# A change to a kernel

A Trainium2 kernel in raw Bass. Each change is traced through the code before it is run; then its result is given, and at the end why.

## The inputs

From the reference program:

~~~python
D_MODEL = 1024
BATCH = 1
SEQ = 1024
DEPTH = 1
N_MIXERS = 2
RMS_EPS = 1e-6
DN_HEAD_DIM = 128
DN_HEADS = D_MODEL // DN_HEAD_DIM
DN_WIDTH = DN_HEADS * DN_HEAD_DIM
DN_CONV = 4
DN_CHUNK = 64
DN_IN = 4 * DN_WIDTH + 2 * DN_HEADS
SWA_HEAD_DIM = 64
SWA_HEADS = D_MODEL // SWA_HEAD_DIM
SWA_KV_HEADS = SWA_HEADS // 8
SWA_GROUP = SWA_HEADS // SWA_KV_HEADS
SWA_QKV = (SWA_HEADS + 2 * SWA_KV_HEADS) * SWA_HEAD_DIM
WINDOW = 128
SWA_BLOCK = WINDOW
NUM_BUCKETS = 32
MAX_DISTANCE = 128
D_FF = 4 * D_MODEL
N_DN_LAYERS = (DEPTH + N_MIXERS - 1) // N_MIXERS
N_SWA_LAYERS = DEPTH // N_MIXERS
CTX_LEN = 256
GRID_W = 64
ATT_HEADS = 8
ATT_KV_HEADS = 2
ATT_GROUP = ATT_HEADS // ATT_KV_HEADS
ATT_HEAD_DIM = 64
ATT_WIDTH = ATT_HEADS * ATT_HEAD_DIM
ATT_KV_WIDTH = ATT_KV_HEADS * ATT_HEAD_DIM
AXIS_DIM = ATT_HEAD_DIM // 2
ROPE_THETA = 10000.0
Q_BLOCK = 128
HG_HEADS = 4
HG_HEAD_DIM = 128
HG_WIDTH = HG_HEADS * HG_HEAD_DIM
MIX_WIDTH = ATT_WIDTH + HG_WIDTH
CHUNK = 64
def setup_inputs(seed=0):
    out = dict(first_inputs(seed))
    for name, value in second_inputs(seed + 1).items():
        if name != "x":
            out[name + "_2"] = value
    return out
def setup_inputs(seed=0):
    import zlib
    import numpy as np
    out = dict(_drawn_inputs(seed))
    spreads = {}
    factors = {'norm_mix': 2.803,
     'norm_mlp': 3.233,
     'norm_final': 2.931,
     'dn_norm_w': 4.665,
     'ctx_2': 8.0,
     'c_ctx_2': 4.302,
     'b_mod_2': 2.704,
     'g_norm1_2': 8.0,
     'g_q_2': 8.0,
     'g_k_2': 8.0,
     'lb_raw_2': 8.0,
     'g_hg_2': 8.0,
     'g_norm2_2': 8.0,
     'g_final_2': 2.732}
    for name, (base, spread) in spreads.items():
        noise = np.random.default_rng([zlib.crc32(name.encode()), seed]).standard_normal(out[name].shape)
        drawn = base * np.exp(spread * noise) if base else spread * noise
        out[name] = __import__('jax').numpy.asarray(drawn.astype(out[name].dtype))
    for name, factor in factors.items():
        out[name] = (out[name] * factor).astype(out[name].dtype)
    return out
~~~

## The kernel

This version passes the check below. Parts that the changes do not touch are left out, as marked.

~~~python
from contextlib import ExitStack
import numpy as np
import concourse.bass as bass
import concourse.mybir as mybir
F32 = mybir.dt.float32
F32R = mybir.dt.float32r
U32 = mybir.dt.uint32
ALU = mybir.AluOpType
ACT = mybir.ActivationFunctionType
AX = mybir.AxisListType
D = 1024
T = 1024
TC = 256
TA = T + TC
KT = 8
H1 = 8
# ... lines 17 to 22 left out
def _par(name, n, at=[0]):
# ... lines 24 to 41 left out
    def up(self, *event):
        self.n += self.step
        assert not event or event not in self.table, event
        self.table[event] = self.n
        return self.sem, self.step
    def at(self, *event):
        return self.sem, self.step if self.known is None else self.known[event]
# ... lines 49 to 69 left out
def mlp_plan(n_ff, ring, group=4):
    plan, done = [], 0
# ... lines 72 to 81 left out
def unit_list():
# ... lines 83 to 101 left out
    units += [("w_out", m, 1024) for m in range(8)]
    return units
UNITS = unit_list()
UNIT = {(name, i): j for j, (name, i, cols) in enumerate(UNITS)}
def mix_steps(on):
    on.mix_tile(0)
    yield None
    on.mix_tile(1)
    yield None
    yield None
    for k in range(KT - 1):
        if 0 < k < KT - 2:
            on.mix_tile(k + 1)
        for part in range(2):
# ... lines 116 to 127 stand in the diff
        j = 4 * h + which
        self.on.unit(j)
        for k in range(KT):
            self.on.piece(j, k, 0)
# ... lines 132 to 134 left out
        self.on.done(j, h, which)
        if which == 3:
            self.ready.add((h, 3))
        else:
            self.taps += [(h, which, t) for t in range(5)]
    def projections(self):
        for h in range(1, H1):
            while self.head < h - 1:
                yield "idle"
            for which in range(4):
# ... lines 145 to 158 stand in the diff
            if step is self:
                self.steps = None
            elif step == "idle":
                return
    def until(self, h, which):
        while (h, which) not in self.ready:
            self.fill()
    def finish(self):
        while self.steps is not None or self.taps:
            self.fill()
class GlaSide:
    def __init__(self, on, steps):
        self.on = on
        self.stage = -1
        self.ready, self.done = set(), set()
        self.steps = steps(self)
# ... lines 175 to 189 left out
        for _ in range(n):
# ... lines 191 to 231 left out
def piece_steps(k, part, ctx):
    n = 3 if ctx else 2
    if 0 < k < KT - 1:
        steps = [(j, i) for i in range(3) for j in range(n)]
    else:
        steps = [(j, i) for j in range(n) for i in range(3)]
# ... lines 238 to 243 left out
class Wide:
    def __init__(self, j0, n_ff, blocks):
        self.j0, self.blocks, self.na = j0, blocks, n_ff
# ... lines 247 to 254 left out
        self.steps = [(v, i) for v in range(2) for i in range(4)] + [(v, i) for v in range(2, n - 2) for i in range(7)]
# ... lines 256 to 271 left out
    def which(self, s, i):
# ... lines 273 to 316 left out
class Kernel:
    def __init__(self, nc, a, out, scratch, known):
        self.nc, self.a, self.out, self.scratch, self.known = nc, a, out, scratch, known
# ... lines 320 to 329 left out
        at, n = PAR[name]
# ... lines 331 to 333 left out
    def put(self, at, shape, dt=F32):
# ... lines 335 to 366 left out
    def memory(self):
# ... lines 368 to 378 left out
        self.b_hi, self.b_lo = (sb([128, KT, T], F32R) for _ in range(2))
# ... lines 380 to 423 left out
        with second:
            with ExitStack() as at:
# ... lines 426 to 442 left out
                a, b, c = (self.raw[(UNIT["win", 14] + i) % RAW] for i in range(3))
                self.prob = [a[:, 0:512], a[:, 512:1024], b[:, 0:512]]
                self.vraw = [c[:, 0:512], c[:, 512:1024], b[:, 512:768]]
            with ExitStack() as gl:
                self.iv = [sb([128, 10, 128], ctx=gl) for _ in range(2)]
                self.B = {n: sb([128, T], ctx=gl) for n in ("hq", "g", "at", "sf", "sb", "sq")}
                self.B |= {n: sb([128, TA], ctx=gl) for n in ("ff0", "ff1", "fb0", "fb1")}
                self.B |= {n: sb([128, TA], ctx=gl) for n in ("kf", "kb")}
                self.qbf, self.kfb = sb([128, 2, T], ctx=gl), sb([128, T], ctx=gl)
                self.B |= {"qb": self.qbf[:, 0, :], "qf": self.qbf[:, 1, :]}
                self.masks = sb([128, 7 * 128], ctx=gl)
                self.small = sb([128, 32], ctx=gl)
                self.s0 = [sb([128, 128], ctx=gl) for _ in range(2)]
# ... lines 456 to 463 stand in the diff
        self.maskl = new("masks_loaded", 16)
        self.xl = [new(f"x{k}_loaded", 16) for k in range(KT)]
        self.wl = [new(f"weights{i}_loaded", 16) for i in range(RAW)]
        self.wlx = new("weights_extra_loaded", 16)
        self.rdl = [new(f"weights_rider{i}_loaded", 16) for i in range(2)]
        self.rtl = new("inner_rider_loaded", 16)
        self.hst = [new(f"inner{i}_stored", 16) for i in range(3)]
        self.tl = [new(f"inner{i}_loaded", 16) for i in range(RING_T)]
        self.wh, self.ww = new("weights_high"), new("weights_low")
        self.gm = new("product_done")
        four = lambda stage: [new(f"{stage}_{e}") for e in ("pe", "act", "dve", "pool")]
        self.n1, self.dn, self.mm1, self.b2 = four("norm1"), four("delta"), four("mlp1"), four("norm2")
# ... lines 476 to 482 stand in the diff
        self.attst = [new(f"attention{i}_stored", 16) for i in range(4)]
        self.glast, self.outst = new("gla_stored", 16), new("out_stored", 16)
        self.n_w = dict.fromkeys("SVD", 0)
    def sp_weights(self, e, upto):
# ... lines 487 to 497 left out
    def act_weights(self, e, upto):
        while self.n_w["S"] < min(upto, len(UNITS)):
            j = self.n_w["S"]
            cols = UNITS[j][2]
            e.wait_ge(*self.wl[j % RAW].at(j))
            if j >= SPL:
                e.wait_ge(*self.gm.at(j - SPL))
            e.activation(self.whi[j % SPL][:, 0:cols], self.raw[j % RAW][:, 0:cols], ACT.Copy).then_inc(*self.wh.up(j))
            self.n_w["S"] += 1
    def dve_weights(self, e, upto):
        while self.n_w["V"] < min(upto, len(UNITS)):
            j = self.n_w["V"]
            cols = UNITS[j][2]
            e.wait_ge(*self.wh.at(j))
            e.tensor_tensor(self.wlo[j % SPL][:, 0:cols], self.raw[j % RAW][:, 0:cols],
                            self.whi[j % SPL][:, 0:cols].bitcast(F32), ALU.subtract).then_inc(*self.ww.up(j))
            self.n_w["V"] += 1
    def gemm_piece(self, e, ps, j, k, part, hi, lo, w0=0, first=True, last=True):
# ... lines 516 to 536 left out
    def pe_start(self, e):
        P, A, V, G = self.n1
        S = self.psl[3]
        for k in range(KT + 1):
# ... lines 541 to 546 left out
            if k < KT:
# ... lines 548 to 552 left out
                if k == KT - 1:
                    ins.then_inc(*self.gm.up(0))
# ... lines 555 to 564 left out
            if k:
# ... lines 566 to 571 left out
                else:
                    ins.then_inc(*self.gm.up(1))
        self.pe_first(e)
    def pe_first(self, e):
        P, A, V, G = self.dn
        S = self.psl[3]
        ident = self.con("ident")
        flat = lambda ap: ap.rearrange("p a b -> p (a b)")
# ... lines 580 to 583 left out
        for k in range(KT + 1):
            for j in (2, 3):
                i = k - j + 2
                if 0 <= i < KT:
# ... lines 588 to 594 left out
                    if i == KT - 1:
                        ins.then_inc(*self.gm.up(j))
            if k == 3:
                e.wait_ge(*V.at("g4"))
                e.matmul(S[:, 512:576], self.con("triu"), flat(self.g1), start=True, stop=True).then_inc(*P.up("gc"))
            if k == 4:
                e.wait_ge(*V.at("gcum"))
                e.matmul(S[:, 0:64], self.con("sel"), flat(self.gcum), start=True, stop=True).then_inc(*P.up("gs"))
                e.transpose(S[0:64, 640:768], flat(self.gcum), ident).then_inc(*P.up("gr"))
    def act_start(self, e):
        P, A, V, G = self.n1
# ... lines 606 to 628 left out
    def act_first(self, e):
        P, A, V, G = self.dn
        S = self.psl[3]
        bt, gt = self.d["x0"], self.d_gt
        on = ActDelta(self, e)
        def tile(k):
            e.wait_ge(*(self.n1[0].at("k", k) if k < KT - 1 else self.gm.at(1)))
            e.wait_ge(*self.n1[2].at("z", k))
            e.activation(self.b_hi[:, k, :], self.d_nz[k % 3], ACT.Copy).then_inc(*self.n1[1].up("h", k))
# ... lines 638 to 654 left out
        on.tap(0, 0, 0)
# ... lines 656 to 658 left out
        e.activation(self.egc, self.gcum, ACT.Exp).then_inc(*A.up("egc"))
        e.wait_ge(*P.at("gs"))
        e.activation(self.gl.rearrange("p a b -> p (a b)"), S[:, 0:64], ACT.Exp).then_inc(*A.up("gl"))
        e.wait_ge(*P.at("gr"))
# ... lines 663 to 676 stand in the diff
    def dve_start(self, e):
        P, A, V, G = self.n1
        for b in self.d_pad:
            e.memset(b[:, 0:3], 0.0).then_inc(*V.up("pad", b is self.d_pad[1]))
        e.wait_ge(*A.at("wba"))
        e.tensor_tensor(self.d_wc[:, :, 16:32], self.par("wba").rearrange("p (k c) -> p k c", c=16),
                        self.d_wc[:, :, 0:16].bitcast(F32), ALU.subtract).then_inc(*V.up("wba"))
        for k in range(KT):
            e.wait_ge(*A.at("h0", k))
            e.scalar_tensor_tensor(out=self.b_lo[:, k, :], in0=self.d_x[:, k, :], scalar=self.par("norm_mix")[:, k:k + 1],
                                   in1=self.b_hi[:, k, :].bitcast(F32), op0=ALU.mult,
                                   op1=ALU.subtract).then_inc(*V.up("l0", k))
# ... lines 689 to 697 left out
    def dve_first(self, e):
        P, A, V, G = self.dn
        S, gt = self.psl[3], self.d_gt
        flat = lambda ap: ap.rearrange("p a b -> p (a b)")
        t1, t2, t3 = self.g1, self.g2, self.g3
        on = DveDelta(self, e)
# ... lines 704 to 715 left out
        e.tensor_tensor(self.b_lo[:, 0, :], self.d_nz[0], self.b_hi[:, 0, :].bitcast(F32),
                        ALU.subtract).then_inc(*self.n1[2].up("l", 0))
# ... lines 718 to 746 left out
        e.tensor_copy(flat(self.gcum), S[:, 512:576]).then_inc(*V.up("gcum"))
        tile(7)
        on.tap(0, 0, 1)
        on.tap(0, 0, 2)
# ... lines 751 to 765 stand in the diff
        for k in range(1, KT - 1):
            e.wait_ge(*A.at("sq", k))
            if k > 1:
                e.wait_ge(*G.at("acc", k - 1))
            e.tensor_tensor(self.d_acc, self.d_sq[0] if k == 1 else self.d_acc, self.d_sq[k % 2],
                            ALU.add).then_inc(*G.up("acc", k))
        for k in range(1, KT):
            e.wait_ge(*A.at("h", k))
            e.tensor_tensor(self.b_lo[:, k, :], self.d_nz[k % 3], self.b_hi[:, k, :].bitcast(F32),
                            ALU.subtract).then_inc(*G.up("l", k))
    def sp_delta(self, e):
        P, A, V, G = self.dn
# ... lines 778 to 783 stand in the diff
        e.wait_ge(*self.rowst.at("rows"))
        row(0, 0, self.d["dt"], self.dtl)
        row(0, 1, self.d["eg"], self.egl)
        for h in range(H1):
            self.sp_weights(e, 4 * h + 9)
            if h + 1 < H1:
                e.wait_ge(*V.at("lt", h, 1))
                row(h + 1, 0, self.d["dt"], self.dtl)
# ... lines 792 to 801 stand in the diff
        P, A, V, G = self.dn
# ... lines 803 to 814 stand in the diff
                if step is self:
# ... lines 816 to 825 stand in the diff
        ns = range(4 * f, 4 * f + 4)
        D0, D1 = self.psl[2], self.psl[3]
        q, k, v = self.d_set[h % 2]
        d, ident = self.d, self.con("ident")
# ... lines 830 to 908 left out
    def pe_delta_rest(self, e, h, side):
        P, A, V, G = self.dn
# ... lines 911 to 914 left out
        def turn(f):
# ... lines 916 to 919 left out
        for n in range(8):
# ... lines 921 to 944 left out
            if n < 7:
                side.fill(1 if h < H1 - 1 else 0)
        side.fill(6)
        turn(1)
        side.fill(3)
    def act_delta(self, e):
        P, A, V, G = self.dn
# ... lines 952 to 957 stand in the diff
        side.finish()
        for f in range(2):
            self.act_mix_last(e, self.mm1, "dn_out", f, V.at("of", H1 - 1, f))
        for s in self.dn:
            e.wait_ge(*s.end())
    def act_decay(self, e, h):
        P, A, V, G = self.dn
        e.wait_ge(*G.at("dd", h))
        e.activation(self.d["dt"], self.d["dt"], ACT.Exp).then_inc(*A.up("dt", h))
    def act_delta_half(self, e, h, f, side):
        P, A, V, G = self.dn
# ... lines 969 to 1019 left out
        e.activation(self.d_set[h % 2][1][:, hs], D1[:, hs], ACT.Copy, scale=-1.0).then_inc(*A.up("wt", h, f))
        yield
    def act_delta_rest(self, e, h, side):
        P, A, V, G = self.dn
# ... lines 1024 to 1032 left out
        for n in range(8):
# ... lines 1034 to 1036 left out
            if n < 7:
                side.fill(1 if h < H1 - 1 else 0)
            if n == 1 and h + 1 < H1:
                self.act_decay(e, h + 1)
            if n == 3:
                square(0)
            if n == 4:
# ... lines 1044 to 1049 stand in the diff
        P, A, V, G = self.dn
# ... lines 1051 to 1056 stand in the diff
        side.finish()
        for f in range(2):
            self.dve_mix_last(e, self.mm1, "dn_out", f)
        for s in self.dn:
            e.wait_ge(*s.end())
    def dve_delta_half(self, e, h, f, side):
        P, A, V, G = self.dn
# ... lines 1064 to 1071 left out
        e.tensor_tensor(d["at"][:, hs], D0[:, hs], d["dt"][:, hs], ALU.mult).then_inc(*V.up("at", h, f))
# ... lines 1073 to 1125 left out
        P, A, V, G = self.dn
# ... lines 1127 to 1180 left out
    def pool_delta(self, e):
        P, A, V, G = self.dn
# ... lines 1183 to 1195 left out
        def decay(h):
            d3 = d["dt"].rearrange("p (n m) -> p n m", n=8)
            e.wait_ge(*self.dtl.at(h))
            e.tensor_tensor(d3, d3, self.gcum[:, :, h][:, :, None].broadcast_to([128, 8, 128]), ALU.subtract).then_inc(*G.up())
# ... lines 1200 to 1206 left out
        for h in range(H1):
# ... lines 1208 to 1213 left out
            for lv in range(2, 7):
# ... lines 1215 to 1226 left out
                if lv in (4, 5):
                    f = lv - 4
                    hs = slice(512 * f, 512 * f + 512)
                    q = self.d_set[h % 2][0]
                    e.wait_ge(*P.at("qtr", h, f))
                    e.wait_ge(*self.egl.at(h))
                    e.tensor_tensor(q[:, hs], q[:, hs], d["eg"][:, hs], ALU.mult).then_inc(*G.up("qd", h, f))
            if h + 1 < H1:
                decay(h + 1)
# ... lines 1236 to 1241 stand in the diff
        return self.z[0] if u[1] == 5 else self.iv[(u[1] - 10) % 2].rearrange("p a b -> p (a b)")
    def sp_mix(self, e, sig, name, free):
        for k in range(KT - 1):
            for sem in free(k):
# ... lines 1246 to 1271 stand in the diff
        e.wait_ge(*made)
        e.activation(self.b_hi[:, KT - 1, c], self.heads[name][1][:, c], ACT.Copy).then_inc(*sig[1].up("ph", KT - 1, half))
    def dve_mix_last(self, e, sig, name, half):
        c = slice(512 * half, 512 * half + 512)
        e.wait_ge(*sig[1].at("ph", KT - 1, half))
        e.tensor_tensor(self.b_lo[:, KT - 1, c], self.heads[name][1][:, c], self.b_hi[:, KT - 1, c].bitcast(F32),
                        ALU.subtract).then_inc(*sig[2].up("pl", KT - 1, half))
    def sp_project(self, e, m, sig, name, xsrc):
        j0 = UNIT[name, 0]
        e.wait_ge(*sig[2].at("pl", KT - 1, 1))
# ... lines 1282 to 1287 left out
    def pe_project(self, e, m, sig, name, free):
        P, A, V, G = sig
        j0 = UNIT[name, 0]
        if name == "w_out":
            rows(e, self.psl[3], self.st[:, 32:40], self.con("ident")).then_inc(*P.up("rf"))
        for half in range(2):
            c = slice(512 * half, 512 * half + 512)
            e.wait_ge(*V.at("pl", KT - 1, half))
            for i in range(2):
# ... lines 1297 to 1299 left out
                if half:
                    ins.then_inc(*self.gm.up(j0 + i))
        for i in range(2, KT):
# ... lines 1303 to 1309 left out
            ins.then_inc(*self.gm.up(j0 + i))
    def pe_stat(self, e, m, sig, tag):
        P, A, V, G = sig
# ... lines 1313 to 1324 left out
        P, A, V, G = sig
# ... lines 1326 to 1331 left out
        P, A, V, G = sig
# ... lines 1333 to 1337 left out
        P, A, V, G = sig
# ... lines 1339 to 1345 left out
        P, A, V, G = sig
# ... lines 1347 to 1351 left out
        P, A, V, G = sig
# ... lines 1353 to 1356 left out
        P, A, V, G = sig
# ... lines 1358 to 1362 left out
    def act_project(self, e, m, sig, name):
        P, A, V, G = sig
        j0 = UNIT[name, 0]
# ... lines 1366 to 1375 left out
        e.wait_ge(*self.gm.at(j0 + KT - 1))
# ... lines 1377 to 1381 left out
    def dve_plain(self, e, m, sig, k):
        e.wait_ge(*sig[1].at("h", k))
        e.scalar_tensor_tensor(out=self.b_lo[:, k, :], in0=m["x"][:, k, :], scalar=self.par("norm_mlp")[:, k:k + 1],
                               in1=self.b_hi[:, k, :].bitcast(F32), op0=ALU.mult, op1=ALU.subtract).then_inc(*sig[2].up("l", k))
    def dve_project(self, e, m, sig, name):
        P, A, V, G = sig
        j0 = UNIT[name, 0]
        for i in range(KT):
# ... lines 1390 to 1396 left out
            e.wait_ge(*self.gm.at(j0 + i))
            e.tensor_tensor(x, x, ps, ALU.add).then_inc(*V.up("add", i))
# ... lines 1399 to 1413 left out
    def sp_mlp(self, e, sig, n_ff, ring, up, down, beside=None):
# ... lines 1415 to 1430 left out
    def pe_mlp(self, e, m, sig, n_ff, ring, up, down, beside=None):
        P, A, V, G = sig
        gated = up == "gu"
        slots = self.mlp_slots(n_ff, ring, gated)
        j0 = UNIT[up, 0]
# ... lines 1436 to 1439 left out
        if gated:
# ... lines 1441 to 1449 left out
            for k in range(1, KT):
                e.wait_ge(*V.at("l", k))
                for part in range(2):
                    for i in range(2):
                        ins = self.gemm_piece(e, self.psl[i], j0 + i, k, part, self.b_hi, self.b_lo)
                        if k == KT - 1 and part == 1:
                            ins.then_inc(*self.gm.up(j0 + i))
        else:
            for i in range(2):
# ... lines 1459 to 1464 left out
                ins.then_inc(*self.gm.up(j0 + i))
# ... lines 1466 to 1479 left out
        for kind, f, n in mlp_plan(n_ff, ring):
            if kind == "up":
                if f >= (1 if gated else 2):
                    for _ in range(2 if gated else 1):
# ... lines 1484 to 1488 left out
                        ins.then_inc(*self.gm.up(j))
# ... lines 1490 to 1494 left out
            for i in range(8):
# ... lines 1496 to 1508 left out
                if i % 2:
                    ins.then_inc(*self.gm.up(j))
                    j += 1
                else:
                    ins.then_inc(*self.gm.up("even", j))
# ... lines 1514 to 1520 left out
    def act_mlp(self, e, m, sig, n_ff, ring, up, down, shift=None, beside=None):
        P, A, V, G = sig
        gated = up == "gu"
        j0 = UNIT[up, 0]
# ... lines 1525 to 1530 left out
        else:
            for f, c in enumerate(HALVES):
                e.wait_ge(*V.at("z", 0, f))
                e.activation(self.b_hi[:, 0, c], m["sq"][0][:, c], ACT.Identity, bias=shift[:, 0:1]).then_inc(*A.up("h", 0, f))
            for k in range(1, KT):
                e.wait_ge(*V.at("z", k))
                e.activation(self.b_hi[:, k, :], m["sq"][k % 2], ACT.Identity, bias=shift[:, k:k + 1]).then_inc(*A.up("h", k))
# ... lines 1538 to 1540 left out
        for kind, f, n in mlp_plan(n_ff, ring):
            if kind == "up":
# ... lines 1543 to 1553 left out
                if gated:
                    e.wait_ge(*self.gm.at(ja))
# ... lines 1556 to 1567 left out
                if f >= ring:
                    e.wait_ge(*self.gm.at(last_unit[group[f - ring]]))
# ... lines 1570 to 1603 left out
        P, A, V, G = sig
# ... lines 1605 to 1624 left out
    def dve_mlp(self, e, m, sig, n_ff, ring, up, down, wcol, shift=None, gate=None, beside=None):
        P, A, V, G = sig
        gated = up == "gu"
        j0 = UNIT[up, 0]
# ... lines 1629 to 1638 left out
        before = {}
        for kind, f, n in mlp_plan(n_ff, ring):
            if kind == "up":
# ... lines 1642 to 1652 left out
                if gated:
                    e.wait_ge(*A.at("act", f))
                    e.wait_ge(*self.gm.at(ja + 1))
                    e.tensor_tensor(b, b, self.psl[self.slot_of(n_ff, ring, gated, f, True)], ALU.mult).then_inc(*V.up("mul", f))
                else:
                    e.wait_ge(*self.gm.at(ja))
# ... lines 1659 to 1664 left out
                e.tensor_tensor(m["ulo"][:, r, :], b, m["uhi"][:, r, :].bitcast(F32), ALU.subtract).then_inc(*V.up("ul", f))
                if beside:
                    next(beside, None)
            else:
                for i in range(8):
                    if i % 2 == 0:
                        self.dve_weights(e, j + 3)
                        j += 1
                        e.wait_ge(*self.gm.at("even", j - 1))
                    else:
                        e.wait_ge(*self.gm.at(j - 1))
# ... lines 1676 to 1689 left out
        V = self.mm1[2]
# ... lines 1691 to 1702 left out
        P, A, V, G = self.mm1
# ... lines 1704 to 1715 left out
        for _ in range(7):
# ... lines 1717 to 1720 left out
        for _ in range(4):
# ... lines 1722 to 1725 left out
        P, A, V, G = self.mm1
# ... lines 1727 to 1740 left out
        for _ in range(5):
# ... lines 1742 to 1746 left out
        for _ in range(2):
# ... lines 1748 to 1754 left out
        P, A, V, G = self.mm1
# ... lines 1756 to 1807 left out
        for _ in range(8):
# ... lines 1809 to 1812 left out
        for _ in range(2):
# ... lines 1814 to 1836 left out
        P, A, V, G = self.b2
        ident = self.con("ident")
        j4, j0 = UNIT["win", 4], UNIT["win", 0]
# ... lines 1840 to 1859 left out
        P, A, V, G = self.b2
# ... lines 1861 to 1878 left out
        P, A, V, G = self.b2
# ... lines 1880 to 1905 left out
        side = GlaSide(on, attention_projections)
# ... lines 1907 to 1931 left out
        P, A, V, G = self.aq
# ... lines 1933 to 1954 left out
        side = PeSide(self, e, self.aq)
        side.free = [("ev", ("win", 4), 0), ("ev", ("win", 4), 0), ("ev", ("win", 0), 0)]
        self.qkv_order(side, lambda n, side: self.pe_qkv_chain(e, n, side))
    def pe_qkv_chain(self, e, n, side):
        P, A, V, G = self.aq
# ... lines 1960 to 1989 left out
        P, A, V, G = self.aq
# ... lines 1991 to 2000 left out
        P, A, V, G = self.aq
# ... lines 2002 to 2035 left out
        P, A, V, G = self.aq
# ... lines 2037 to 2077 left out
        P, A, V, G = self.aq
# ... lines 2079 to 2096 left out
        P, A, V, G = self.at
# ... lines 2098 to 2110 left out
    def pe_attend(self, e):
        P, A, V, G = self.at
# ... lines 2113 to 2133 left out
        def turn(i):
# ... lines 2135 to 2174 left out
        P, A, V, G = self.at
# ... lines 2176 to 2197 left out
        P, A, V, G = self.at
# ... lines 2199 to 2257 left out
        P, A, V, G = self.at
# ... lines 2259 to 2279 left out
        part, blocks, (step, two), inner = one.ap
# ... lines 2281 to 2286 left out
        V = self.gs[2]
        self.after_attend(e)
        e.dma_start(self.masks, self.a["masks"]).then_inc(*self.maskl.up("gla"))
        j0 = UNIT["win", 14]
# ... lines 2291 to 2301 left out
    def pe_gla(self, e):
        P, A, V, G = self.gs
        side = self.gla_side(PeSide(self, e, self.gs))
        D0, D1 = self.psl[2], self.psl[3]
        B, ident = self.B, self.con("ident")
# ... lines 2307 to 2371 left out
        P, A, V, G = self.gs
        i = u[1] - 6
        part, h = i // 4, i % 4
# ... lines 2375 to 2378 left out
        if part in (2, 3):
# ... lines 2380 to 2395 left out
    def act_gla(self, e):
        P, A, V, G = self.gs
        side = self.gla_side(ActSide(self, e, self.gs, self.gla_into))
        D0, D1 = self.psl[2], self.psl[3]
        B, small = self.B, self.small
# ... lines 2401 to 2435 left out
        P, A, V, G = self.gs
# ... lines 2437 to 2462 left out
        e.tensor_tensor(qv[:, :, a], qv[:, :, a], fq, ALU.mult).then_inc(*sig.up("up", h, lv))
# ... lines 2464 to 2466 left out
    def dve_gla(self, e):
        P, A, V, G = self.gs
        side = self.gla_side(DveSide(self, e))
        D0, D1 = self.psl[2], self.psl[3]
        B, small, s0 = self.B, self.small, self.s0
# ... lines 2472 to 2543 left out
                e.tensor_tensor(o[:, c], o[:, c], D0[:, c], ALU.mult).then_inc(*V.up("on", h, i))
# ... lines 2545 to 2551 left out
    def pool_gla(self, e):
        P, A, V, G = self.gs
        B = self.B
# ... lines 2555 to 2590 left out
    def sp_wide(self, e, w):
        P, A, V, G = self.mm2
# ... lines 2593 to 2615 left out
        for s, (v, i) in enumerate(w.steps):
# ... lines 2617 to 2642 left out
            for n in range(7 * len(w.blocks)):
                if w.t_free(n) == (v, i):
# ... lines 2645 to 2649 left out
                    e.dma_start(w.t_slot(n).bitcast(F32),
                                self.scratch[3][product, :, w.place[pairs[0]]:w.place[pairs[0]] + len(pairs), :]).then_inc(*self.tl[n % RING_T].up(n))
    def pe_wide(self, e, w):
        P, A, V, G = self.mm2
# ... lines 2654 to 2741 left out
    def act_wide_high(self, e, w, s):
        P, A, V, G = self.mm2
# ... lines 2744 to 2746 left out
        if s < 6:
            e.wait_ge(*self.gm.at(w.j0 - SPL + s // 2))
        else:
            e.wait_ge(*P.at("st", *w.steps[s - 6]))
# ... lines 2751 to 2756 left out
    def dve_wide_low(self, e, w, s):
        P, A, V, G = self.mm2
# ... lines 2759 to 2762 left out
        e.tensor_tensor(lo, w.weight(*w.steps[s]), hi.bitcast(F32), ALU.subtract).then_inc(*V.up("wlo", s))
    def act_wide(self, e, w):
        P, A, V, G = self.mm2
# ... lines 2766 to 2862 left out
    def dve_wide(self, e, w):
        P, A, V, G = self.mm2
        jw = UNIT["w_out", 0]
        mod = self.mod
        e.tensor_tensor(self.st[:, 40:44], mod[:, 28:32, 0], mod[:, 24:28, 0], ALU.subtract).then_inc(*V.up("shift"))
        for i in range(KT):
            if i:
                self.dve_weights(e, jw + i + 3)
            e.wait_ge(*self.xl[i].at("w_out"))
# ... lines 2872 to 2879 left out
            e.wait_ge(*self.gm.at(jw + i))
# ... lines 2881 to 2894 left out
        def plain(k, f):
            b = self.wide_plain(w, k, f)
            e.wait_ge(*A.at("xh", k, f))
            e.scalar_tensor_tensor(out=b[:, 512:1024], in0=self.x2[:, k, HALVES[f]], scalar=mod[:, 24 + k, 0:1],
                                   in1=b[:, 0:512].bitcast(F32), op0=ALU.add, op1=ALU.subtract).then_inc(*V.up("xs", k, f))
# ... lines 2900 to 2919 left out
        for k in range(4):
            t = self.wide_raw(1, k)
            e.tensor_tensor(t, self.x2[:, k, 512:1024], t, ALU.subtract).then_inc(*V.up("xr", 1, k))
# ... lines 2923 to 2941 left out
        for s in range(8, len(w.steps)):
# ... lines 2943 to 2950 left out
            if piece:
# ... lines 2952 to 2954 left out
                e.tensor_tensor(b[:, 512:1024], w.source(p, PIECES7[n]), b[:, 0:512].bitcast(F32),
                                ALU.subtract).then_inc(*V.up("tlo", p, n))
    def dve_wide_add(self, e, w, t, i):
        P, A, V, G = self.mm2
# ... lines 2959 to 2971 left out
        P, A, V, G = self.mm2
# ... lines 2973 to 2988 left out
            e.tensor_tensor(out, kept, bank, ALU.add).then_inc(*V.up("add" + name, v))
# ... lines 2990 to 2995 left out
    def pool_wide(self, e, w):
        P, A, V, G = self.mm2
# ... lines 2998 to 3003 left out
        def s3(v):
            e.tensor_tensor(w.quad(v, "21"), w.quad(v, "11"), w.quad(v, "21"), ALU.subtract).then_inc(*G.up("S3", v))
        def s2(v):
            e.wait_ge(*V.at("wlo", w.index[v, 1]))
            e.tensor_tensor(w.weight(v, 2), w.weight(v, 1), w.quad(v, "11"), ALU.subtract).then_inc(*G.up("S2", v))
        def s4(v):
            e.wait_ge(*V.at("wlo", w.index[v, 2]))
            e.tensor_tensor(w.weight(v, 3), w.quad(v, "12"), w.weight(v, 2), ALU.subtract).then_inc(*G.up("S4", v))
# ... lines 3012 to 3019 left out
        for k in range(4):
            e.wait_ge(*V.at("xr", 1, k))
            e.tensor_tensor(z(k, 1), z(k + 4, 1), z(k, 1), ALU.subtract).then_inc(*G.up("xr", 4, k))
# ... lines 3023 to 3025 left out
        for k in range(4):
            e.wait_ge(*V.at("xl", 1, k))
            e.tensor_tensor(t(k), z(k + 4, 1), t(k), ALU.subtract).then_inc(*G.up("xr", 2, k))
        s2(2)
        s4(2)
        for k in range(4):
            e.wait_ge(*V.at("xl", 2, k))
            e.tensor_tensor(t(k), z(k + 4, 0), t(k), ALU.subtract).then_inc(*G.up("xr", 6, k))
        def hidden(p):
# ... lines 3035 to 3038 left out
            e.tensor_tensor(tq[0], u["12"], u["11"], ALU.subtract).then_inc(*G.up("t", p, 1))
            e.tensor_tensor(tq[2], u["22"], u["12"], ALU.subtract).then_inc(*G.up("t", p, 4))
            e.wait_ge(*G.at("t", p, 1))
            e.tensor_tensor(tq[1], u["22"], tq[0], ALU.subtract).then_inc(*G.up("t", p, 2))
            e.wait_ge(*G.at("t", p, 2))
            e.tensor_tensor(tq[3], u["21"], tq[1], ALU.subtract).then_inc(*G.up("t", p, 6))
# ... lines 3045 to 3069 left out
        V = self.mm2[2]
# ... lines 3071 to 3077 left out
        P, A, V, G = self.mm2
# ... lines 3079 to 3082 left out
        P, A, V, G = self.mm2
# ... lines 3084 to 3087 left out
        P, A, V, G = self.mm2
# ... lines 3089 to 3146 left out
    def pool_program(self, e):
# ... lines 3148 to 3150 left out
        for k in range(1, KT):
            e.wait_ge(*self.mm1[1].at("sq", "c", k))
            if k > 1:
                e.wait_ge(*self.mm1[3].at("acc", "c", k - 1))
            e.tensor_tensor(self.c_acc, self.c_sq[0] if k == 1 else self.c_acc, self.c_sq[k % 2],
                            ALU.add).then_inc(*self.mm1[3].up("acc", "c", k))
        self.pool_stat2(e, self.m1, self.mm1)
# ... lines 3158 to 3164 left out
            block.tensor(self.tensor_program)
            block.vector(self.vector_program)
            block.scalar(self.scalar_program)
            block.gpsimd(self.pool_program)
        self.ctx.close()
# ... lines 3170 to 3175 stand in the diff
        if k == 0 and part == 0:
            self.e.wait_ge(*self.k.dn[1].at("ev", 4 * H1 - 2 + i))
        self.k.pe_mix(self.e, self.k.mm1, "dn_out", i, k, part)
    def unit(self, j):
        self.e.wait_ge(*self.k.ww.at(j))
        if j >= 2:
            self.e.wait_ge(*self.k.dn[1].at("ev", j - 2))
    def piece(self, j, k, part):
# ... lines 3184 to 3189 stand in the diff
        pass
# ... lines 3191 to 3196 stand in the diff
        pass
    def unit(self, j):
        self.k.act_weights(self.e, j + 3)
    def piece(self, j, k, part):
        pass
    def done(self, j, h, which):
        k, e = self.k, self.e
        P, A, V, G = k.dn
        e.wait_ge(*k.gm.at(j))
        if which == 3:
            if h >= 2:
                e.wait_ge(*V.at("of", h - 2, 1))
            e.activation(k.d_z[h % 2], k.psl[j % 2], ACT.Silu).then_inc(*A.up("ev", j))
            return
        c = 3 * h + which
        e.wait_ge(*(V.at("tap", c - 2, 3) if c >= 2 else k.n1[2].at("pad", True)))
        e.activation(k.d_pad[c % 2][:, 3:T + 3], k.psl[j % 2], ACT.Copy).then_inc(*A.up("ev", j))
    def tap(self, h, which, t):
        k, e = self.k, self.e
        P, A, V, G = k.dn
        c = 3 * h + which
        dst = k.d_set[h % 2][which]
        if t == 0:
            cw = k.par("conv")[:, (which * 8 + h) * 4:(which * 8 + h) * 4 + 4]
            e.wait_ge(*(V.at("scale", which) if c < 2 else A.at("ev", 4 * h + which)))
            if h >= 2:
                e.wait_ge(*(P.at("o", h - 2, 7) if which < 2 else k.odl[h % 2].at(h - 2)))
            e.activation(dst, k.d_pad[c % 2][:, 0:T], ACT.Copy, scale=cw[:, 0:1]).then_inc(*A.up("tap", c))
        elif t == 4:
            e.wait_ge(*V.at("tap", c, 3))
            e.activation(dst, dst, ACT.Silu).then_inc(*A.up("silu", h, which))
# ... lines 3228 to 3233 stand in the diff
        pass
    def unit(self, j):
        self.k.dve_weights(self.e, j + 3)
    def piece(self, j, k, part):
        pass
    def done(self, j, h, which):
        pass
    def tap(self, h, which, t):
        k, e = self.k, self.e
        P, A, V, G = k.dn
        c = 3 * h + which
        dst = k.d_set[h % 2][which]
        if 1 <= t <= 3:
            cw = k.par("conv")[:, (which * 8 + h) * 4:(which * 8 + h) * 4 + 4]
            e.wait_ge(*(A.at("tap", c) if t == 1 else V.at("tap", c, t - 1)))
            e.scalar_tensor_tensor(out=dst, in0=k.d_pad[c % 2][:, t:t + T], scalar=cw[:, t:t + 1], in1=dst,
                                   op0=ALU.mult, op1=ALU.add).then_inc(*V.up("tap", c, t))
class SpSide:
# ... lines 3252 to 3258 left out
    def turn(self, u, j):
# ... lines 3260 to 3262 left out
class PeSide:
    def __init__(self, k, e, sig):
        self.k, self.e, self.sig = k, e, sig
        self.free = [None, None, None]
        self.bank = [k.ps[:, 0:512], k.ps[:, 512:1024], k.ps[:, 1024:1024 + TC]]
    def mix_tile(self, k):
        pass
    def mix_piece(self, i, k, part):
        if k == 0 and part == 0:
            for p in ((0, 1), (2,))[i]:
                self.e.wait_ge(*self.sig[1].at(*self.free[p]))
        self.k.pe_mix(self.e, self.k.mm2, "w_out", i, k, part)
    def unit(self, u):
        self.e.wait_ge(*self.k.ww.at(UNIT[u]))
    def piece(self, u, k, part):
# ... lines 3278 to 3280 left out
        for p, i, last in piece_steps(k, part, ctx):
# ... lines 3282 to 3285 left out
            if last:
                ins.then_inc(*(s.gm.up(j) if p == (2 if ctx else 1) else self.sig[0].up("pc", u, p)))
                self.free[p] = ("ev", u, p)
    def turn(self, u, j):
# ... lines 3290 to 3300 left out
class ActSide:
    def __init__(self, k, e, sig, into):
        self.k, self.e, self.sig, self.into = k, e, sig, into
    def mix_tile(self, k):
        self.k.act_mix(self.e, self.k.mm2, "w_out", k)
    def mix_piece(self, i, k, part):
        pass
    def unit(self, u):
        self.k.act_weights(self.e, UNIT[u] + 3)
    def piece(self, u, k, part):
        s, e = self.k, self.e
        ctx = with_context(u)
        for p, i, last in piece_steps(k, part, ctx):
            if last:
                e.wait_ge(*(s.gm.at(UNIT[u]) if p == (2 if ctx else 1) else self.sig[0].at("pc", u, p)))
# ... lines 3316 to 3318 left out
    def turn(self, u, j):
        pass
    def turned(self, u):
# ... lines 3322 to 3324 left out
        for j in range(3):
            n = min(4, 10 - 4 * j)
            if u == ("win", 5):
                if j == 0:
                    e.wait_ge(*s.ww.at(UNIT["win", 14] + 1))
# ... lines 3330 to 3333 left out
class DveSide:
    def __init__(self, k, e):
        self.k, self.e = k, e
    def mix_tile(self, k):
        self.k.dve_mix(self.e, self.k.mm2, "w_out", k)
    def mix_piece(self, i, k, part):
        pass
# ... lines 3341 to 3344 left out
    def turn(self, u, j):
# ... lines 3346 to 3359 left out
        part = w[128 * f:128 * (f + n)].reshape(n, 128, m // 256, 2, 128).transpose(2, 1, 3, 0, 4).reshape(m // 256, 128, 256 * n)
# ... lines 3361 to 3407 left out
        at, n = PAR[name]
# ... lines 3409 to 3436 left out
        "dn_out": tiles(f["dn_w_out"][0])[0],
        "up": tiles(f["mlp_w_up"][0])[0],
# ... lines 3439 to 3443 left out
        "w_out": tiles(f["w_out_2"][0])[0],
# ... lines 3445 to 3455 left out
SCRATCH = 3
def build(make, arrays):
    known = {}
    for _ in range(2):
# ... lines 3460 to 3462 left out
        scratch = [nc.dram_tensor(f"scratch{i}", [128, KT, T], F32).ap() for i in range(SCRATCH)]
        scratch.append(nc.dram_tensor("inner2", [7, 128, FF2 // 2, 1024], F32).ap())
# ... lines 3465 to 3476 left out
~~~

## The check

Each version is built for the chip and then run in the instruction-level simulator with its race detector on. The run must end, and the outputs must be finite and agree with the reference within bounds. A version can fail by a data race, a semaphore race, a deadlock, NaN or inf, wrong values, a read of memory that it has not written, or a refusal by the build. The simulator fills memory that was never written with NaN and refuses most reads of bytes that still belong to an earlier tile.

## Change 1, to the kernel above

~~~diff
--- before.py
+++ after.py
@@ -116,12 +116,28 @@
             for i in range(2):
                 on.mix_piece(i, k, part)
                 yield None
+def mix_ahead(on):
+    on.mix_start()
+    for i in range(2):
+        for k in range(2):
+            for part in range(2):
+                on.mix_piece(i, k, part)
+                yield None
+        on.mix_tile(2 + i)
+    for k in range(2, KT - 1):
+        if k + 2 < KT - 1:
+            on.mix_tile(k + 2)
+        for part in range(2):
+            for i in range(2):
+                on.mix_piece(i, k, part)
+                yield None
 class DeltaSide:
     def __init__(self, on):
         self.on = on
         self.head = -1
         self.mixing = False
-        self.taps = [(0, 2, t) for t in range(1, 5)]
+        self.taps = [None, None, (0, 2, 4)]
+        self.given = 0
         self.ready = {(0, 0), (0, 1), (0, 3)}
         self.steps = self.projections()
     def project(self, h, which):
@@ -145,14 +161,21 @@
                 yield from self.project(h, which)
         while not self.mixing:
             yield "idle"
-        yield from mix_steps(self.on)
+        yield from mix_ahead(self.on)
+    def ahead(self, n):
+        for _ in range(n):
+            next(self.steps)
+        self.given = n
     def fill(self, n=1):
         for _ in range(n):
-            if self.taps:
-                h, which, t = self.taps.pop(0)
-                self.on.tap(h, which, t)
-                if t == 4:
-                    self.ready.add((h, which))
+            tap = self.taps.pop(0) if self.taps else None
+            if tap:
+                self.on.tap(*tap)
+                if tap[2] == 4:
+                    self.ready.add(tap[0:2])
+            if self.given:
+                self.given -= 1
+                continue
             if self.steps is None:
                 return
             step = next(self.steps, self)
@@ -456,8 +479,10 @@
         self.x2 = sb([128, KT, T], side="right")
         self.wide_memory()
         flat = self.iv[0].rearrange("p a b -> p (a b)")
-        self.heads = {"dn_out": (self.d_set[0], self.d_set[(H1 - 1) % 2][2]),
-                      "w_out": ([b[:, 0:T] for b in (flat, self.B["ff0"], self.B["fb0"])], self.B["qf"])}
+        pads, old = [b[:, 0:T] for b in self.d_pad], self.d_set[(H1 - 2) % 2]
+        three = [b[:, 0:T] for b in (flat, self.B["ff0"], self.B["fb0"])]
+        self.heads = {"dn_out": (pads + old[0:2] + pads + old[2:3], self.d_set[(H1 - 1) % 2][2]),
+                      "w_out": ([three[k % 3] for k in range(KT - 1)], self.B["qf"])}
     def signals(self):
         new = lambda name, step=1: Signal(self, name, step)
         self.const, self.parl = new("const_loaded", 16), new("params_loaded", 16)
@@ -476,7 +501,7 @@
         self.aq, self.at, self.gs, self.mm2 = four("qkv"), four("attend"), four("gla"), four("mlp2")
         self.rowst, self.dtl, self.egl = (new(n, 16) for n in ("rows_stored", "decay_loaded", "start_loaded"))
         self.odl = [new(f"delta{i}_stored", 16) for i in range(2)]
-        self.pol = [new(f"mixed{i}_loaded", 16) for i in range(3)]
+        self.pol = [new(f"mixed{i}_loaded", 16) for i in range(4)]
         self.modl = [new(f"mod{i}_loaded", 16) for i in range(2)]
         self.xst, self.ropel = new("x_stored", 16), new("rope_loaded", 16)
         self.stack = [new(f"stack{i}_copied", 16) for i in range(3)]
@@ -663,14 +688,14 @@
         e.activation(self.d_rows[0:64, 0, :], S[0:64, 640:768], ACT.Copy)
         e.activation(self.d_rows[0:64, 1, :], S[0:64, 640:768], ACT.Exp).then_inc(*A.up("rows"))
         on.tap(0, 1, 0)
+        self.act_weights(e, 5)
         e.wait_ge(*V.at("g5"))
         e.activation(self.kdf, self.g2, ACT.Exp).then_inc(*A.up("kdf"))
-        self.act_weights(e, 5)
+        on.done(2, 0, 2)
         e.activation(self.beta, gt[:, :, 0:8], ACT.Sigmoid).then_inc(*A.up("beta"))
         on.tap(0, 0, 4)
+        on.tap(0, 2, 0)
         on.tap(0, 1, 4)
-        on.done(2, 0, 2)
-        on.tap(0, 2, 0)
         on.done(3, 0, 3)
         e.wait_ge(*V.at("dd"))
         e.activation(self.d["dt"], self.d["dt"], ACT.Exp).then_inc(*A.up("dt", 0))
@@ -751,15 +776,18 @@
         on.tap(0, 0, 3)
         e.wait_ge(*A.at("gl"))
         e.tensor_tensor(flat(t2), S[:, 0:64], flat(self.gcum), ALU.subtract).then_inc(*V.up("g5"))
+        self.dve_weights(e, 5)
         on.tap(0, 1, 1)
         on.tap(0, 1, 2)
         on.tap(0, 1, 3)
-        self.dve_weights(e, 5)
         d3 = self.d["dt"].rearrange("p (n m) -> p n m", n=8)
         e.wait_ge(*self.dtl.at(0))
         e.tensor_tensor(d3, d3, self.gcum[:, :, 0][:, :, None].broadcast_to([128, 8, 128]), ALU.subtract).then_inc(*V.up())
         e.wait_ge(*V.last())
         e.tensor_tensor(d3, d3, self.each(self.con("later")), ALU.add).then_inc(*V.up("dd"))
+        on.tap(0, 2, 1)
+        on.tap(0, 2, 2)
+        on.tap(0, 2, 3)
     def pool_start(self, e):
         P, A, V, G = self.n1
         e.memset(self.d["t"], 0.0).then_inc(*self.dn[3].up("t0"))
@@ -778,6 +806,9 @@
         def row(h, which, to, sig):
             src = self.scratch[1][0:64].rearrange("(n h) k t -> n h k t", h=8)[:, h, which, 0:128]
             e.dma_start(to.rearrange("p (n t) -> p n t", n=8), src[None].broadcast_to([128, 8, 128])).then_inc(*sig.up(h))
+        def mixed(k):
+            e.wait_ge(*self.odl[k % 2].at(k))
+            e.dma_start(self.heads["dn_out"][0][k], self.scratch[0][:, k, :]).then_inc(*self.pol[k % 4].up("dn_out", k))
         self.sp_weights(e, 7)
         e.wait_ge(*A.at("rows"))
         e.dma_start(self.scratch[1][0:64, 0:2, 0:128], self.d_rows[0:64]).then_inc(*self.rowst.up("rows"))
@@ -792,10 +823,20 @@
                 self.sp_weights(e, min(4 * h + 11, 4 * H1 + 3))
                 e.wait_ge(*G.at("qd", h, 1))
                 row(h + 1, 1, self.d["eg"], self.egl)
+                if h == H1 - 2:
+                    for k in range(2):
+                        e.wait_ge(*V.at("tap", 3 * (H1 - 1) + 1 + k, 3))
+                        mixed(k)
+                    e.wait_ge(*P.at("o", h, 7))
+                    mixed(2)
+                    mixed(3)
                 e.wait_ge(*V.at("of", h, 1))
                 e.dma_start(self.scratch[0][:, h, :], self.d_set[h % 2][2]).then_inc(*self.odl[h % 2].up(h))
-        stored = lambda k: [self.odl[k % 2].at(k)]
-        self.sp_mix(e, self.mm1, "dn_out", lambda k: stored(k) + [P.at("o", H1 - 2, 7) if k < 2 else self.odl[0].at(H1 - 2)])
+        for k in range(2):
+            e.wait_ge(*self.mm1[3].at("pl", k))
+            mixed(4 + k)
+        e.wait_ge(*self.mm1[2].at("pl", 2))
+        mixed(6)
         for s in self.dn:
             e.wait_ge(*s.end())
     def pe_delta(self, e):
@@ -803,12 +844,15 @@
         side = DeltaSide(PeDelta(self, e))
         for h in range(H1):
             side.head = h
+            if h == 0:
+                side.ahead(8)
             side.until(h, 1)
             self.delta_halves(side, h, [self.pe_delta_half(e, h, f, side) for f in range(2)])
             self.pe_delta_rest(e, h, side)
         side.finish()
     def delta_halves(self, side, h, halves):
         turn = 0
+        side.mixing = h == H1 - 1
         while halves:
             for f, g in enumerate(list(halves)):
                 step = next(g, self)
@@ -816,10 +860,9 @@
                     halves.remove(g)
                 elif h < H1 - 1:
                     side.fill(1 if step is None else step)
-                elif turn < 5 or turn % 3 == (0 if f else 2):
+                elif turn < 5 or f and turn % 3 == 0:
                     side.fill(1)
             turn += 1
-            side.mixing = h == H1 - 1 and turn >= 3
     def pe_delta_half(self, e, h, f, side):
         P, A, V, G = self.dn
         hs = slice(512 * f, 512 * f + 512)
@@ -952,6 +995,8 @@
         side = DeltaSide(ActDelta(self, e))
         for h in range(H1):
             side.head = h
+            if h == 0:
+                side.ahead(8)
             side.until(h, 1)
             self.delta_halves(side, h, [self.act_delta_half(e, h, f, side) for f in range(2)])
             self.act_delta_rest(e, h, side)
@@ -1044,6 +1089,11 @@
                 root(0)
         square(1)
         root(1)
+        if h == H1 - 2:
+            for k in range(2):
+                e.wait_ge(*self.mm1[0].at("used", k))
+                e.wait_ge(*self.pol[k].at("dn_out", k))
+                e.activation(self.b_hi[:, k, :], self.heads["dn_out"][0][k], ACT.Copy).then_inc(*self.mm1[1].up("ph", k))
         side.fill(6)
         side.fill(3)
     def dve_delta(self, e):
@@ -1051,6 +1101,8 @@
         side = DeltaSide(DveDelta(self, e))
         for h in range(H1):
             side.head = h
+            if h == 0:
+                side.ahead(8)
             side.until(h, 1)
             self.delta_halves(side, h, [self.dve_delta_half(e, h, f, side) for f in range(2)])
             self.dve_delta_rest(e, h, side)
@@ -1236,6 +1288,11 @@
                 for f in range(2):
                     e.wait_ge(*P.at("v", h, 4 * f + 3))
                     one(h + 1, f)
+            if h == H1 - 2:
+                for k in range(2):
+                    e.wait_ge(*self.mm1[1].at("ph", k))
+                    e.tensor_tensor(self.b_lo[:, k, :], self.heads["dn_out"][0][k], self.b_hi[:, k, :].bitcast(F32),
+                                    ALU.subtract).then_inc(*self.mm1[3].up("pl", k))
         for s in self.dn:
             e.wait_ge(*s.end())
     def tokens_of(self, u):
@@ -1246,26 +1303,26 @@
                 e.wait_ge(*sem)
             if k >= 3:
                 e.wait_ge(*sig[2].at("pl", k - 3))
-            e.dma_start(self.heads[name][0][k % 3], self.scratch[0][:, k, :]).then_inc(*self.pol[k % 3].up(name, k))
+            e.dma_start(self.heads[name][0][k], self.scratch[0][:, k, :]).then_inc(*self.pol[k % 3].up(name, k))
     def pe_mix(self, e, sig, name, i, k, part):
         j = UNIT[name, 0] + i
         if k == 0 and part == 0:
             e.wait_ge(*self.ww.at(j))
         if i == 0 and part == 0:
-            e.wait_ge(*sig[2].at("pl", k))
+            e.wait_ge(*sig[3 if name == "dn_out" and k < 2 else 2].at("pl", k))
         self.gemm_piece(e, self.psl[i], j, k, part, self.b_hi, self.b_lo)
     def act_mix(self, e, sig, name, k):
-        j0 = UNIT[name, 0]
-        if k == 0:
-            self.act_weights(e, j0 + 3)
-            e.wait_ge(*self.gm.at(j0 - 1))
-        e.wait_ge(*self.pol[k % 3].at(name, k))
-        e.activation(self.b_hi[:, k, :], self.heads[name][0][k % 3], ACT.Copy).then_inc(*sig[1].up("ph", k))
+        if k == 0 and name == "w_out":
+            self.act_weights(e, UNIT[name, 0] + 3)
+        if k == 0 or k == 2 and name == "dn_out":
+            e.wait_ge(*self.gm.at(UNIT[name, 0] - 1))
+        e.wait_ge(*self.pol[k % (4 if name == "dn_out" else 3)].at(name, k))
+        e.activation(self.b_hi[:, k, :], self.heads[name][0][k], ACT.Copy).then_inc(*sig[1].up("ph", k))
     def dve_mix(self, e, sig, name, k):
         if k == 0:
             self.dve_weights(e, UNIT[name, 0] + 3)
         e.wait_ge(*sig[1].at("ph", k))
-        e.tensor_tensor(self.b_lo[:, k, :], self.heads[name][0][k % 3], self.b_hi[:, k, :].bitcast(F32),
+        e.tensor_tensor(self.b_lo[:, k, :], self.heads[name][0][k], self.b_hi[:, k, :].bitcast(F32),
                         ALU.subtract).then_inc(*sig[2].up("pl", k))
     def act_mix_last(self, e, sig, name, half, made):
         c = slice(512 * half, 512 * half + 512)
@@ -3170,6 +3227,8 @@
 class PeDelta:
     def __init__(self, k, e):
         self.k, self.e = k, e
+    def mix_start(self):
+        pass
     def mix_tile(self, k):
         pass
     def mix_piece(self, i, k, part):
@@ -3184,6 +3243,8 @@
         ins = self.k.gemm_piece(self.e, self.k.psl[j % 2], j, k, part, self.k.b_hi, self.k.b_lo)
         if k == KT - 1 and part == 1:
             ins.then_inc(*self.k.gm.up(j))
+        if j == 4 * H1 - 1 and k < 2 and part == 1:
+            ins.then_inc(*self.k.mm1[0].up("used", k))
     def done(self, j, h, which):
         pass
     def tap(self, h, which, t):
@@ -3191,6 +3252,8 @@
 class ActDelta:
     def __init__(self, k, e):
         self.k, self.e = k, e
+    def mix_start(self):
+        self.k.act_weights(self.e, UNIT["dn_out", 0] + 3)
     def mix_tile(self, k):
         self.k.act_mix(self.e, self.k.mm1, "dn_out", k)
     def mix_piece(self, i, k, part):
@@ -3228,6 +3291,8 @@
 class DveDelta:
     def __init__(self, k, e):
         self.k, self.e = k, e
+    def mix_start(self):
+        self.k.dve_weights(self.e, UNIT["dn_out", 0] + 3)
     def mix_tile(self, k):
         self.k.dve_mix(self.e, self.k.mm1, "dn_out", k)
     def mix_piece(self, i, k, part):
~~~

### Trace

1. The hunks in order.
- `mix_ahead` is new. `DeltaSide.taps` becomes `[None, None, (0, 2, 4)]`, and `given`/`ahead` are added.
- `heads["dn_out"]` becomes seven buffers: pad0, pad1, old[0], old[1], pad0, pad1, old[2]. `w_out` becomes `three[k % 3]`. `pol` grows to 4.
- `act_first`: `act_weights(5)`, `done(2, 0, 2)` and `tap(0, 2, 0)` move earlier. `dve_first`: `dve_weights(5)` moves up and taps (0,2,1..3) are added.
- `sp_delta`: `mixed(k)` loads tiles 0 to 3 during head 6 and 4 to 6 after the loop.
- `ahead(8)` is added on three engines. `mixing` is set at the start of head 7, with a new fill rule.
- ACT writes `b_hi` tiles 0, 1 at the end of head 6, and Pool writes `b_lo` tiles 0, 1.
- `pe_mix`, `act_mix` and `dve_mix` are re-indexed, and `mix_start` and the event `used` are added.

2. ACT start. `done(2,0,2)` has c = 2, waits `gm.at(2)` and `V.at("tap", 0, 3)`, then writes d_pad[0] from psl[0]. Could it overtake a reader of pad 0? DVE runs `on.tap(0, 0, 3)` before its "g5", and ACT already waits on g5. DVE tap 1 had waited on ACT tap 0, so both readers are covered. `tap(0,2,0)` waits `A.at("ev", 2)`, incremented just before, and no printed line makes it depend on tap (0,1,4). Closed.

3. DVE start. `dve_weights(5)` waits `wh.at(4)`. ACT issues that conversion before its wait on g5, after "rows" and `tap(0,1,0)`. Is there a cycle? ACT needs wl(4), which SP issues in `sp_weights(e, 7)` before its wait on rows, and `gm.at(4 - SPL)`. The value of SPL is left out. `unit(j)` converts j+2 while PE has not issued gm(j), so SPL is at least 3 and the wait is gm(1) or earlier. Nothing points back. Next, DVE taps (0,1,·) precede dd, and taps (0,2,·) follow it. ACT runs tap(0,2,0), tap(0,1,4), done(3), then waits dd. Each wait meets something already issued on the other queue.

4. Are the taps of (0,2) issued twice? The list now holds only t = 4, and t = 1, 2, 3 come from `dve_first`. ACT's t = 4 waits `V.at("tap", 2, 3)`, and `(0,2)` becomes ready at the third fill on all engines. The None entries skip both `on.tap` and `ready.add`. Each event occurs once.

5. `ahead(8)`. `head` is 0, so `while self.head < h - 1` with h = 1 does not idle, and eight `next` calls enter unit 4. PE waits ww(4), made in `dve_first`, and ev 2, made in `act_first`, then writes psl[0]. ACT `unit(4)` converts weights 5 and 6, needing at most gm(3), which PE issued in `pe_first`. DVE waits wh(5), wh(6). The next eight fills skip the step through `given`, so later fills keep their old position. Closed.

6. SP loads in head 6. For pads, the wait is `V.at("tap", 3 * 7 + 1 + k, 3)`: c = 22 for k = 0 and 23 for k = 1. c % 2 gives pad 0 and pad 1, and no later c exists. The ACT reader (t = 0) is ordered before DVE t = 1. Columns 0:3 are lost, but no tap remains. For old = d_set[0], the wait is `P.at("o", 6, 7)`, the guard the removed line put on these buffers. The old load also stood after SP's wait on `V.at("of", 6, 1)`; the new ones stand before it. Would ACT or DVE still touch q or k of head 6 then, say as scratch for the squares? Those lines are left out. The recycling tap for `which < 2` waits `P.at("o", h - 2, 7)` explicitly, which agrees with P o as the last use, though it is not proof.

7. DRAM reads. `mixed(k)` waits `odl[k % 2].at(k)`. The Trainium skill's DMA page warns that two DMAs in flight on one semaphore let a count be met early. The store of head h needs data in d_set[h%2][2], whose tap waited `odl[h % 2].at(h - 2)`, so the stores on one odl are never in flight together. Tile 6 waits for odl(6), the store out of the very buffer it overwrites. Closed.

8. `pol` with four slots: k = 0..6 use 0,1,2,3,0,1,2. `mixed(4)` and `mixed(5)` wait `mm1[3]` pl 0 and pl 1. Those waited ph 0 and 1, which waited pol. `mixed(6)` waits `mm1[2]` pl 2, after ph 2 and pol[2]. Each reuse comes after the former load was awaited. For pads, pl covers the Pool read and, through ph, the ACT read. `w_out` keeps k % 3 in `sp_mix` and `act_mix`.

9. Writing `b_hi[:, 0:2]` in head 6. ACT waits `used` k, put on the last matmul of `piece(31, k, 1)`. The tensor page of the Trainium skill says matmuls complete in program order, so all earlier readers of tile k, part 0 included, are finished. Pool writes `b_lo` after ph k, hence after `used` too. Its operands are SBUF, as in the existing Pool low-part lines. PE waits `sig[3]` pl for k < 2 and `sig[2]` for the rest. Tile 2 waits `gm.at(31)` and tiles 3 to 6 follow in ACT order. Closed.

10. Can ACT's new waits block it for ever? They stand after `root(1)` in head 6, before the last nine fills. They need PE to reach piece(31,1,1), and DVE tap (23,3), whose t = 0 is an ACT tap. If that tap fell into the last nine fills, ACT and SP would wait on each other. If a project takes 16 steps (two pieces per k, a yield each), a head takes 64. `done(30)` then runs in the 49th step, and piece(31,1,1) in the 52nd. Taps (7,2,0) to (7,2,3) are fills 50 to 53. With 66 fills in a head, 57 precede the insertion: 42 in the halves and 15 in the chunks. That leaves four fills of margin. The yields inside the half generators are left out, so this remains conditional.

11. Does SP's stall hurt others? Before it, SP has issued weights up to 34 (`min(4 * h + 11, 4 * H1 + 3)` = 35) and both rows of head 7. `mix_start` needs 34 at most. The held store of head 6 is needed only by tile 6. Pool waits on ph 0 after `one(7, f)`, and ACT's road to ph 0 needs nothing of Pool's head 7. Closed.

12. Head 7. `mix_ahead` runs k = 0, 1 for i = 0, then for i = 1, with tiles 2 and 3 between, then k = 2..6 with tiles 4, 5, 6 at k = 2, 3, 4. Every tile precedes its piece. The first piece waits ev 30 for psl[0] and ev 31 for psl[1]. Each unit has its own psl, so splitting the accumulation order mixes no sums. `finish` would drain whatever the fills of head 7 left.

13. Weighing. No printed line gives a fault. The riskiest new access is the early overwrite of tiles 0 and 1 of `b_hi`, closed by `wait_ge(*self.mm1[0].at("used", k))`. What remains is the fill count of step 10 (a deadlock) and hidden users of d_set[0] in step 6 (a race). Both rest on left-out lines, and both fit the numbers that are shown. The forecast is a pass.

Verdict before the run: it passes the check (chance of passing: 77 in 100).

### Result

The version passed the check. It also gave the right result on a Trainium2 chip.

## Why change 1 passed

A near version failed with a semaphore race:

~~~text
SemaphoreRace: Activation (I-23690) waits for semaphore $171 mixed0_loaded >= 16, which can be met by SP (I-221) (incremented it to 16) and also by SP (I-229) (incremented it to 32): on hardware the wait may pass after either.
~~~

From that version to this one:

~~~diff
--- before.py
+++ after.py
@@ -502,5 +502,5 @@
         self.rowst, self.dtl, self.egl = (new(n, 16) for n in ("rows_stored", "decay_loaded", "start_loaded"))
         self.odl = [new(f"delta{i}_stored", 16) for i in range(2)]
-        self.pol = [new(f"mixed{i}_loaded", 16) for i in range(3)]
+        self.pol = [new(f"mixed{i}_loaded", 16) for i in range(4)]
         self.modl = [new(f"mod{i}_loaded", 16) for i in range(2)]
         self.xst, self.ropel = new("x_stored", 16), new("rope_loaded", 16)
@@ -809,5 +809,5 @@
         def mixed(k):
             e.wait_ge(*self.odl[k % 2].at(k))
-            e.dma_start(self.heads["dn_out"][0][k], self.scratch[0][:, k, :]).then_inc(*self.pol[k % 3].up("dn_out", k))
+            e.dma_start(self.heads["dn_out"][0][k], self.scratch[0][:, k, :]).then_inc(*self.pol[k % 4].up("dn_out", k))
         self.sp_weights(e, 7)
         e.wait_ge(*A.at("rows"))
@@ -836,4 +836,5 @@
             e.wait_ge(*self.mm1[3].at("pl", k))
             mixed(4 + k)
+        e.wait_ge(*self.mm1[2].at("pl", 2))
         mixed(6)
         for s in self.dn:
@@ -1316,5 +1317,5 @@
         if k == 0 or k == 2 and name == "dn_out":
             e.wait_ge(*self.gm.at(UNIT[name, 0] - 1))
-        e.wait_ge(*self.pol[k % 3].at(name, k))
+        e.wait_ge(*self.pol[k % (4 if name == "dn_out" else 3)].at(name, k))
         e.activation(self.b_hi[:, k, :], self.heads[name][0][k], ACT.Copy).then_inc(*sig[1].up("ph", k))
     def dve_mix(self, e, sig, name, k):
~~~

The easiest place to break is the loads' semaphores, because SP now issues tiles 0 to 3 in head 6 with no wait for a consumer between them.

The near version used `self.pol[k % 3]`, so tiles 0 and 3 both incremented `mixed0_loaded`. The message shows the Activation wait for 16 open to SP (I-221), to 16, and SP (I-229), to 32. With a step of 16, these are the first two increments of `self.pol[0]`, from `mixed(0)` and `mixed(3)`. Nothing made SP wait for ACT's read of tile 0 before issuing tile 3.

With `k % 4`, tiles 0 to 3 each have their own semaphore. The reuses are 0 and 4, 1 and 5, 2 and 6. SP waits `self.mm1[3].at("pl", k)` before tiles 4 and 5, and `self.mm1[2].at("pl", 2)` before tile 6. Each `pl` follows its `ph`, and each `ph` follows ACT's wait on that load, so the earlier wait has passed before the next increment is issued.

The deciding rule comes from the message: a wait must not be satisfiable by an increment that it did not count and that is ordered neither after the wait nor after the increments that it counted. The Trainium skill's DMA page gives the hardware ground: two DMAs in flight sharing a semaphore can fill the count before the first has fully landed. What the near version does on a chip is not run.

The trace in hindsight. Step 8 decided it: slots 0,1,2,3,0,1,2, with the fitting `pl` wait before each reuse. The near version had the waits on pl 0 and pl 1, but it lacked the fourth slot and the wait on pl 2, so its reuse of slot 0 by tile 3 had no such wait. Step 7 had already cited the page's warning about shared semaphores, but for the stores. Step 13 ranked the `b_hi` overwrite as riskiest; its guard `used` is real too. Steps 3, 6 and 10 rested partly on left-out lines: the value of SPL, hidden users of `d_set[0]`, and 66 fills per head. The pass settles that no deadlock or race was reported from them in the simulator, and the chip run gave the right result; it does not confirm the margin of four fills.

To carry over. When DMA loads are moved earlier on a rotating set of semaphores, list for each semaphore its successive loads and check, where a consumer waits for the former load's count alone, that the issuing engine waits for the former load's full count or for something that follows the consumer's wait on that load.
